# A change to a kernel

A Trainium2 kernel in raw Bass. Each change is traced through the code before it is run; then its result is given, and at the end why.

## The inputs

From the reference program:

~~~python
D_MODEL = 1024
BATCH = 1
SEQ = 128
DEPTH = 1
DEC_BATCH = 1
DEC_SEQ = 512
PAST_LEN = 128
GRID_W = 64
HEAD_DIM = 64
N_HEADS = D_MODEL // 128
N_KV_HEADS = N_HEADS // 4
KV_GROUP = N_HEADS // N_KV_HEADS
ATTN_CH = N_HEADS * HEAD_DIM
KV_CH = N_KV_HEADS * HEAD_DIM
CONV_CH = D_MODEL // 2
CONV_WIDTH = 31
POOL_WINDOWS = (2, 4, 8, 16)
POOL_GROUPS = 4
POOL_CH = D_MODEL // 2
POOL_GROUP_CH = POOL_CH // POOL_GROUPS
FOURIER_HEADS = 4
FOURIER_CH = D_MODEL // 2
FOURIER_HEAD_CH = FOURIER_CH // FOURIER_HEADS
MIX_WIDTH = ATTN_CH + CONV_CH + POOL_CH + FOURIER_CH
IN_COLS = ATTN_CH + 2 * KV_CH + 2 * CONV_CH + POOL_CH + FOURIER_CH
N_EXPERT_GROUPS = 4
EXPERTS_PER_GROUP = 4
N_EXPERTS = N_EXPERT_GROUPS * EXPERTS_PER_GROUP
TOP_K_IN_GROUP = 2
EXPERT_FF = D_MODEL // 4
ROPE_THETA = 10000.0
ROPE_PAIRS_PER_AXIS = HEAD_DIM // 4
Q_BLOCK = 128
EPS = 1e-6
N_MOD = 6
kernel_name = 'hybrid_flow_prefix_trunk_step'
~~~

The reference program's inputs, by name, type and shape:

~~~text
x_prompt: float32 [1, 128, 1024]
x_sample: float32 [1, 512, 1024]
cache_k: float32 [1, 1, 128, 2, 64]
cache_v: float32 [1, 1, 128, 2, 64]
c: float32 [1, 1024]
c_ctx: float32 [1024]
w_ada: float32 [1, 1024, 6144]
b_ada: float32 [1, 6144]
norm_mix: float32 [1, 1024]
norm_ffn: float32 [1, 1024]
w_in: float32 [1, 1024, 2816]
w_out: float32 [1, 2048, 1024]
q_norm: float32 [1, 64]
k_norm: float32 [1, 64]
conv_w: float32 [1, 31, 512]
conv_b: float32 [1, 512]
conv_ln_g: float32 [1, 512]
conv_ln_b: float32 [1, 512]
pool_w: float32 [1, 4, 128, 128]
pool_scale: float32 [1, 512]
router_group_w: float32 [1, 1024, 4]
router_group_b: float32 [1, 4]
router_expert_w: float32 [1, 1024, 16]
router_expert_b: float32 [1, 16]
moe_w_gate: float32 [1, 16, 1024, 256]
moe_w_up: float32 [1, 16, 1024, 256]
moe_w_down: float32 [1, 16, 256, 1024]
final_norm: float32 [1024]
~~~

## The kernel

This version passes the check below. Parts that the changes do not touch are left out, as marked.

~~~python
from contextlib import ExitStack
import numpy as np
import concourse.bass as bass
from concourse import mybir
P = 128
D = 1024
KB = D // P
N_LAT, N_CTX = 512, 128
TOK = N_LAT + N_CTX
TT = TOK // P
LT = N_LAT // P
HEADS, KV, HD = 8, 2, 64
GRP = HEADS // KV
# ... lines 14 to 21 left out
NE, EPG, NG, FF = 16, 4, 4, 256
CH = 256
# ... lines 24 to 32 left out
ROW_C, ROW_NMIX, ROW_NFFN, ROW_FIN, ROW_BADA, ROW_CB, ROW_LG, ROW_LB, ROW_PS = 0, 16, 24, 32, 40, 88, 92, 96, 100
N_ROWS = 104
C_ID, C_DCH, C_DPR, C_EDGE, N_CST = 0, 128, 384, 640, 768
R_U, R_TID, R_TRASH, R_E, R_IOTA, N_RT = 0, 128, 133, 136, 152, 168
N_OV = 10
NTILE = NE + N_OV
Q1 = NE // 2
SETS = 3
def build(nc, x_prompt, x_sample, cache_k, cache_v, c, c_ctx, w_ada, b_ada, norm_mix, norm_ffn, w_in, w_out,
# ... lines 42 to 48 stand in the diff
    ZERO_SLOT = (ADA1 + N_WIN + ADA2 + 3) % NRAW
    RAW = 16512
    HL = RAW + 32768
    XT = HL + 32768
    R1 = XT + 20480
    R2 = R1 + 40960
    L = R2 + 40960
    SM = L + 40960
    place = [SM]
    def at(name, shape, off, dt=f32):
        return nc.alloc_sbuf_tensor_at(name, [P] + shape, dt, offset=off)
    def small(name, shape, dt=f32):
        n = 4
        for s in shape:
            n *= s
        place[0] += (-place[0]) % 32
        t = at(name, shape, place[0], dt)
        place[0] += n
        return t
# ... lines 68 to 112 left out
    g2t = at("g2t", [2, D], L)
# ... lines 114 to 119 left out
    rbias = at("rbias", [20], L + 38176)
    lgT = at("lgT", [TOK], L + 38272)
# ... lines 122 to 124 left out
    zeros = at("zeros", [D], RAW + 8192 * ZERO_SLOT)
    rp = [R2 + 32768]
    def rsmall(name, shape, dt=f32):
        n = 4
        for s in shape:
            n *= s
        t = at(name, shape, rp[0], dt)
        rp[0] += n + (-n) % 32
        assert rp[0] <= R2 + 40960
        return t
    lg, eq, oh = rsmall("lg", [TT, 20]), rsmall("eq", [TT, 4]), rsmall("oh", [TT, 4])
    seen, e_in, oh1, oh2 = rsmall("seen", [TT, 1]), rsmall("e_in", [TT, 4]), rsmall("oh1", [TT, 4]), rsmall("oh2", [TT, 4])
    e2, ge4, eg = rsmall("e2", [TT, 4]), rsmall("ge4", [TT, 4]), rsmall("eg", [TT, NG, EPG])
    gm, m1, m2, gw, pe2, rden2 = (rsmall(n, [TT]) for n in ("gm", "m1", "m2", "gw", "pe2", "rden2"))
    A12, AA = rsmall("A12", [2, TT, NG, EPG]), rsmall("AA", [TT, NG, EPG])
    A1, A2 = A12[:, 0], A12[:, 1]
# ... lines 141 to 147 stand in the diff
    M_SLOT = [R1 + 8192 * n for n in range(5)] + [R2 + 8192 * n for n in range(4)]
    m_raw = [at(f"m_raw{n}", [CHUNK], o) for n, o in enumerate(M_SLOT)]
# ... lines 150 to 152 left out
    d_hi = [at(f"d_hi{q}", [2, D], RAW + 16384 + 8192 * q, f32r) for q in range(2)]
    xt_h = [at(f"xt_h{q}", [KB, P], HL + 16384 + 8192 * q, f32r) for q in range(2)]
# ... lines 155 to 167 stand in the diff
    vec, tapw = small("vec", [N_ROWS]), small("tapw", [TAPS * 4])
    condT = small("condT", [KB, 2])
# ... lines 170 to 176 stand in the diff
    assert place[0] <= 229344, place[0]
    ctx = ExitStack()
    PS = ctx.enter_context(nc.psum_tensor("ps", [P, 4096], f32))
    def pair(n, w=TOK):
        return PS[:, 1024 * n:1024 * n + w]
    def halves(n):
        return PS[:, 1024 * n:1024 * n + 1024].rearrange("p (h x) -> p h x", h=2)[:, :, 0:TOK // 2]
    def bank(n, a=0, b=512):
        return PS[:, 512 * n + a:512 * n + b]
    def sem(name):
        return ctx.enter_context(nc.semaphore(name))
    def sems(names):
        return [sem(n) for n in names.split()]
    tile_moved = [sem(f"tile_moved{t}") for t in range(TT)]
    raw_in = [sem(f"raw_in{s}") for s in range(NRAW)]
    cst_in, rows_in, tabs_in, dft_in, poolw_in, cache_in, out_sent, zlist_in, tiles_in, g1_in, rt_in, arow_in = sems(
        "cst_in rows_in tabs_in dft_in poolw_in cache_in out_sent zlist_in tiles_in g1_in rt_in arow_in")
    dve_chain, pool_chain = sems("dve_chain pool_chain")
    ones_set, rowsT, vec_made, cond_made, sq_made, var_made, rs_raw, xs_made, xT_ps, xn_made = sems(
        "ones_set rowsT vec_made cond_made sq_made var_made rs_raw xs_made xT_ps xn_made")
    ada_used, a1_made, a1T_ps, gain_made, hf_made, hhi_made, hlo_made = sems(
        "ada_used a1_made a1T_ps gain_made hf_made hhi_made hlo_made")
    hi_made, lo_made, lo_early, win_used, pads_set, unit_ps, unit_out, glu_made, conv_made = sems(
        "hi_made lo_made lo_early win_used pads_set unit_ps unit_out glu_made conv_made")
    qk_var, qk_rsraw, qk_made, pooled_made, arow_fin, rows_sent = sems(
        "qk_var qk_rsraw qk_made pooled_made arow_fin rows_sent")
    sums_ps, mean_read, csq_made, fpq_ps, fpq_made, lnv_made, ln_raw, ln_app, silu_z, cmix_hi, cmix_lo = sems(
        "sums_ps mean_read csq_made fpq_ps fpq_made lnv_made ln_raw ln_app silu_z cmix_hi cmix_lo")
    pm_ps, pm_hi, pm_lo, fm_ps, fm_hi, fm_lo = sems("pm_ps pm_hi pm_lo fm_ps fm_hi fm_lo")
    khi_made, klo_made, v1_made, kT_ps, kT_made = sems("khi_made klo_made v1_made kT_ps kT_made")
    kB_set, qs_hi, qs_lo, qb_ps, qb_made, s_ps, mx_made, tail_made, m_made, st_ps, p_made, pv_step, cx_made = sems(
        "kB_set qs_hi qs_lo qb_ps qb_made s_ps mx_made tail_made m_made st_ps p_made pv_step cx_made")
    rd_made, cn_made, am_hi, am_lo = sems("rd_made cn_made am_hi am_lo")
# ... lines 210 to 232 stand in the diff
    N_ROUND = ADA2 // NRAW
    def raw_count(n):
# ... lines 235 to 246 left out
    def raw_set(i):
        return i % SETS if isinstance(i, int) else NE % SETS
    def hi_set(i):
        return i % 2 if isinstance(i, int) else 0
    def xt_set(i):
        return i % 2 if isinstance(i, int) else 0
# ... lines 253 to 275 left out
    def _(sp):
# ... lines 277 to 315 left out
        sp.dma_start(mod_rows, arow[0:2, :]).then_inc(rows_sent, 16)
# ... lines 317 to 320 left out
        for cnd in range(2):
            sp.dma_start(g1t[:, cnd, :], row[cnd, 0].partition_broadcast(P)).then_inc(g1_in, 16)
        for cnd in range(2):
            sp.dma_start(sh2t[:, cnd, :], row[cnd, 1].partition_broadcast(P)).then_inc(tiles_in, 16)
            sp.dma_start(gain2t[:, cnd, :], row[cnd, 2].partition_broadcast(P)).then_inc(tiles_in, 16)
            sp.dma_start(g2t[:, cnd, :], row[cnd, 3].partition_broadcast(P)).then_inc(tiles_in, 16)
# ... lines 327 to 337 left out
        sp.dma_start(iota[:, :], rt_d[:, N_RT:N_RT + P]).then_inc(iota_in, 16)
        for m in range(3):
            load_weights(sp, 0, 0, m)
        for t in range(TT):
            sp.wait_ge(h2_made, t + 1)
            sp.dma_start(h2_rows[t * P:(t + 1) * P, :], h2k[t][:, :]).then_inc(tile_moved[t], 16)
# ... lines 344 to 354 left out
        sp.wait_ge(np_made, 1)
        extra = sp.value_load(npi[0:1, 0:1], min_val=1, max_val=N_OV)
        with sp.Fori(0, extra) as r:
            e = sp.value_load(tile_e[0:1, bass.ds(r + NE, 1)], min_val=0, max_val=NE - 1)
            sp.wait_ge(hid_made[NE % SETS], r + NE // SETS)
            load_weights(sp, e, NE % SETS, 0)
# ... lines 361 to 368 stand in the diff
        for t in range(TT):
            sp.wait_ge(tile_moved[t], 48)
        sp.wait_ge(rows_sent, 16)
        sp.wait_ge(zlist_in, 16)
        sp.wait_ge(out_sent, 32)
    @block.tensor
    def _(pe):
# ... lines 376 to 380 left out
        def transposes():
            for k in range(KB):
# ... lines 383 to 386 left out
                for t in range(TT):
                    tr = pe.transpose(pair(k % 3)[:, t * P:(t + 1) * P], xs[:, t, k * P:(k + 1) * P], idc)
                tr.then_inc(xT_ps, 1)
        def ada_chunk(w, out):
            for k in range(KB):
                mm = pe.matmul(out[0:2, 0:CH], condT[:, k, :], w[:, k * CH:(k + 1) * CH], start=(k == 0), stop=(k == KB - 1))
            mm.then_inc(ada_used, 1)
# ... lines 394 to 410 left out
        for j, (k0, nk, _, cols) in enumerate(W_IN):
# ... lines 412 to 415 left out
            for v in range(2 if j < N_CHAN else TT):
# ... lines 417 to 419 left out
                for k in range(nk):
# ... lines 421 to 423 left out
                    if j < N_CHAN:
# ... lines 425 to 430 left out
                        for c in range(2):
                            tok = slice(c * TOK // 2, (c + 1) * TOK // 2)
                            mm = pe.matmul(out[:, c], wl, hT[:, k, 0, tok], start=False, stop=last)
                    else:
                        tok = slice(v * P, (v + 1) * P)
                        out = bank(UNIT_BANK[u], 0, cols)
                        mm = split_mm(out, hT[:, k0 + k, 0, tok], hT[:, k0 + k, 1, tok], hi[:, k, :], lo[:, k, :], first, last)
                if ends:
                    mm.then_inc(unit_ps, 1)
            if ends:
                unit += 2 if j < N_CHAN else TT
            else:
                mm.then_inc(win_used, 1)
# ... lines 444 to 452 left out
        def over_channels(out, rows):
            for blk in range(4):
                for a, b in ((0, 512), (512, CY)):
                    mm = pe.matmul(out[:, a:b], ones[:, :], rows[:, blk, a:b], start=(blk == 0), stop=(blk == 3))
            return mm
        over_channels(pair(0, CY), cy).then_inc(sums_ps, 1)
# ... lines 459 to 473 left out
        over_channels(pair(0, CY), csq).then_inc(sums_ps, 1)
# ... lines 475 to 484 left out
        for g in range(4):
# ... lines 486 to 493 left out
            pe.matmul(out[:, N_LAT:TOK], pool_wt[:, g, :], pool_u[:, g, 2 * PPAD + N_LAT:2 * PPAD + TOK], start=True, stop=True).then_inc(pm_ps, 1)
        for h in range(4):
            pe.wait_ge(pm_lo, min(h + 2, 4)) if h < 3 else pe.wait_ge(fm_lo, 1)
            out = pair((2 + h) % 3)
            for a, b in ((0, N_LAT), (N_LAT, TOK)):
                pe.matmul(out[:, a:b], cst[:, C_DCH:C_DCH + P], fpq[:, h, 0, a:b], start=True, stop=False)
                mm = pe.matmul(out[:, a:b], cst[:, C_DCH + P:C_DCH + 2 * P], fpq[:, h, 1, a:b], start=False, stop=True)
            mm.then_inc(fm_ps, 1)
# ... lines 502 to 514 left out
        def scores(u, t):
# ... lines 516 to 519 left out
            if u < HEADS:
# ... lines 521 to 525 left out
                for hl in range(2):
                    mm = pe.matmul(bank(n % 2), q, kHL[:, hl, g, 0:512], start=(hl == 0), stop=(hl == 1))
            else:
                g = u - HEADS
                for j in range(GRP):
                    for hl in range(2):
                        mm = pe.matmul(bank(n % 2, j * P, (j + 1) * P), qT[u % 4][:, j * P:(j + 1) * P], kHL[:, hl, g, 640:768], start=(hl == 0), stop=(hl == 1))
            mm.then_inc(s_ps, 1)
# ... lines 534 to 542 left out
        def values(u, kt):
# ... lines 544 to 548 left out
            if u < HEADS:
                o = u % 2
                mm = pe.matmul(out, v1[:, kt, u // GRP, o:o + 2, :].rearrange("p a d -> p (a d)"), pb[n % 6][:, :], start=(kt == 0), stop=(kt == 4))
            else:
                for o in range(2):
                    half = slice(o * 256, (o + 1) * 256)
                    mm = pe.matmul(out[:, half], v1[:, 5, u - HEADS, o:o + 2, :].rearrange("p a d -> p (a d)"), pb[n % 6][:, half], start=True, stop=True)
            mm.then_inc(pv_step, 1)
# ... lines 557 to 575 left out
        for i in range(N_WO):
# ... lines 577 to 580 left out
            for t in range(TT):
# ... lines 582 to 584 left out
                for kk in range(4):
                    m = mixrow(4 * cc + kk)
                    mm = split_mm(bank((5 * n + t) % 8), m[:, 0, tok], m[:, 1, tok], hi[:, kk, :], lo[:, kk, :], i % 4 == 0 and kk == 0, cc == 3 and kk == 3)
                if cc == 3:
                    mm.then_inc(mo_ps, 1)
            if cc < 3:
                mm.then_inc(wo_used, 1)
# ... lines 592 to 598 left out
        for t in range(TT):
# ... lines 600 to 606 left out
            for k in range(KB):
                mm = pe.matmul(bank(6 + t % 2, 0, P)[0:20, :], wr[:, k, :], h2T[t % 2][:, k, :], start=(k == 0), stop=(k == KB - 1))
            mm.then_inc(lgT_ps, 1)
# ... lines 610 to 613 left out
        pe.wait_ge(A_made, 1)
        used = AA[:, :, :, :].rearrange("p t g e -> p (t g e)")
        pe.matmul(bank(1, 0, TT * NE), rt[:, R_U:R_U + P], used, start=True, stop=True)
        pe.matmul(bank(1, 128, 128 + TT * NE), ones[:, :], used, start=True, stop=True).then_inc(rank_ps, 1)
# ... lines 618 to 624 stand in the diff
            if not isinstance(i, int) or i >= 2:
                pe.wait_ge(xt_lo, i)
            out = pair(3 if isinstance(i, int) and i == 1 else 0, D)
            if isinstance(i, int) and i == 0:
                pe.wait_ge(idx_made, 1)
            rows = xg[q][:, :].rearrange("p (c k) -> p k c", k=KB)
# ... lines 631 to 633 left out
        def gate_up(i):
# ... lines 635 to 638 left out
            for k in range(KB):
# ... lines 640 to 642 left out
                mm = pe.matmul(out, xt_l[q][:, k, :], gu_hi[q][:, k, :], start=False, stop=(k == KB - 1))
            mm.then_inc(gu_ps, 1)
# ... lines 645 to 651 left out
        def down(i):
# ... lines 653 to 655 left out
            if not isinstance(i, int) or i >= 1:
                pe.wait_ge(ys_made, i)
            for f in range(2):
                for n in range(2):
                    half = slice(n * 512, (n + 1) * 512)
                    mm = split_mm(bank(6 + n), ht_h[q][:, f, :], ht_l[q][:, f, :], d_hi[q][:, f, half], d_lo[s][:, f, half], f == 0, f == 1)
            mm.then_inc(dn_ps, 1)
# ... lines 663 to 674 left out
        pe.wait_ge(np_made, 1)
        extra = pe.value_load(npi[0:1, 0:1], min_val=1, max_val=N_OV)
# ... lines 677 to 682 left out
    def _(act):
# ... lines 684 to 701 left out
        def ada_row(n):
            act.wait_ge(ada_used, n + 1)
            act.activation(a1row[0:2, n * CH:(n + 1) * CH], bank(6 + n % 2)[0:2, 0:CH], ACT.Copy).then_inc(a1_made, 1)
# ... lines 705 to 715 left out
        def split_hi(j):
# ... lines 717 to 722 left out
            act.activation(w_hi[j % 2][:, :], raw[(ADA1 + j) % NRAW][:, :], ACT.Copy).then_inc(hi_made, 1)
# ... lines 724 to 728 left out
        for k in range(KB):
# ... lines 730 to 732 left out
            for cnd, (a, b) in enumerate(((0, N_LAT), (N_LAT, TOK))):
                act.activation(hf[k % 2][:, a:b], xn[:, k, a:b], ACT.Identity, bias=mods[:, k, cnd:cnd + 1],
                               scale=gain1[:, k, cnd:cnd + 1]).then_inc(hf_made, 1)
            act.wait_ge(hf_made, 2 * k + 2)
            act.activation(hT[:, k, 0, :], hf[k % 2][:, :], ACT.Copy).then_inc(hhi_made, 1)
# ... lines 738 to 745 left out
        for j, (k0, nk, col, cols) in enumerate(W_IN):
            for v in range((2 if j < N_CHAN else TT) if k0 + nk == KB else 0):
# ... lines 748 to 750 left out
                if j in (0, 2, 4, 5):
# ... lines 752 to 754 left out
                    act.activation(dst[:, 2 * edge + N_LAT:2 * edge + TOK], out[:, 1, N_LAT - TOK // 2:TOK // 2], ACT.Copy).then_inc(unit_out, 1)
# ... lines 756 to 760 left out
                elif j in (7, 10):
                    act.activation(qkv[:, v, col:col + cols], out, ACT.Copy).then_inc(unit_out, 1)
                else:
                    act.activation(fu[:, v, :], out, ACT.Copy).then_inc(unit_out, 1)
# ... lines 765 to 768 left out
        def ada_rows(r):
            act.wait_ge(ada_used, ADA1 + (r + 1) * NRAW)
            act.activation(arow[0:2, r * NRAW * CH:(r + 1) * NRAW * CH], pair(2 + r % 2, NRAW * CH)[0:2, :], ACT.Copy).then_inc(a1_made, 1)
# ... lines 772 to 777 left out
        for n in range(8):
            act.wait_ge(fpq_ps, n + 1)
            act.activation(fpq[:, n // 2, n % 2, :], pair((1 + n) % 3), ACT.Copy).then_inc(fpq_made, 1)
# ... lines 781 to 791 left out
        for kt in range(6):
# ... lines 793 to 795 left out
            act.activation(ks[kt % 2][:, 0, :, :, :], ksrc.rearrange("p (j d) -> p j d", j=KV).unsqueeze(2).broadcast_to([P, KV, 2, HD]),
                           ACT.Copy).then_inc(khi_made, 1)
# ... lines 798 to 803 left out
        act.activation(ln_r[:, :], ln_r[:, :], ACT.Exp, scale=-0.5).then_inc(ln_raw, 1)
        for blk in range(4):
# ... lines 806 to 810 left out
            for a, b, o in ((0, N_LAT, 0), (N_LAT, TOK, HALF)):
                act.activation(gate_s[blk % 2][:, a:b], cy[:, blk, a + o:b + o], ACT.Silu, bias=vec[:, ROW_LB + blk:ROW_LB + blk + 1],
                               scale=vec[:, ROW_LG + blk:ROW_LG + blk + 1]).then_inc(silu_z, 1)
            act.wait_ge(silu_z, 2 * blk + 2)
            act.activation(mix1[:, 4 + blk, 0, :], gate_s[blk % 2][:, :], ACT.Copy).then_inc(cmix_hi, 1)
        act.wait_ge(cmix_lo, 4)
        for g in range(4):
            act.wait_ge(pm_ps, g + 1)
            act.activation(mix2[:, 4 + g, 0, :], pair((1 + g) % 3), ACT.Copy, scale=vec[:, ROW_PS + g:ROW_PS + g + 1]).then_inc(pm_hi, 1)
        for h in range(4):
            act.wait_ge(fm_ps, h + 1)
            act.activation(mix2[:, h, 0, :], pair((2 + h) % 3), ACT.Copy).then_inc(fm_hi, 1)
        act.wait_ge(qk_made, 5)
        act.wait_ge(fm_ps, 4)
        for kt in range(6):
            vsrc = cv[:, :] if kt == 0 else qkv[:, kt - 1, 640:768]
            act.activation(v1[:, kt, :, 0:3:2, :], vsrc.rearrange("p (j d) -> p j d", j=KV).unsqueeze(2).broadcast_to([P, KV, 2, HD]),
                           ACT.Copy).then_inc(v1_made, 1)
        def queries_hi(u):
            if u >= 3:
                act.wait_ge(qb_ps, QB.index(("m", u - 3)) + 1)
            act.activation(qs[u % 3][:, :, 0, :], qkv[:, 0:LT, u * HD:(u + 1) * HD], ACT.Copy).then_inc(qs_hi, 1)
        def rows_out(what, u):
            act.wait_ge(qb_ps, QB.index((what, u)) + 1)
            act.activation((qT[u % 4] if what == "q" else qT2[u % 2])[:, :], bank(5), ACT.Copy).then_inc(qb_made, 1)
        def probs(u, kt):
# ... lines 837 to 840 left out
            act.activation(pb[n % 6][:, :], bank(3 + n % 2), ACT.Exp, scale=HD ** -0.5).then_inc(p_made, 1)
        def take_out(u):
            act.wait_ge(pv_step, key_count(u, n_keys(u)))
            if u < HEADS:
# ... lines 845 to 848 left out
                act.activation(dn[a:a + 64, :], bank(6 + u % 2)[b:b + 64, :], ACT.Copy).then_inc(cx_made, 1)
# ... lines 850 to 856 left out
        def attn_hi(e):
            act.wait_ge(cn_made, e + 1)
            if e < 4:
                act.activation(mix1[:, e, 0, 0:N_LAT], cx[:, :], ACT.Copy).then_inc(am_hi, 1)
            else:
                g = e - 4
                act.activation(mix1[:, 2 * g:2 * g + 2, 0, N_LAT:TOK], cx[:, 0:256].rearrange("p (b q) -> p b q", b=2), ACT.Copy).then_inc(am_hi, 1)
        act.wait_ge(zlist_in, 32)
        for u in range(3):
            queries_hi(u)
        act.activation(qc[:, :, 0, :], qkv[:, LT, 0:512].rearrange("p (h d) -> p h d", h=HEADS), ACT.Copy).then_inc(qs_hi, 1)
# ... lines 868 to 890 left out
        def wo_split(i):
# ... lines 892 to 900 left out
            act.activation(w_hi[i % 2][:, :], raw[(WO_FIRST + i) % NRAW][:, :], ACT.Copy).then_inc(wo_hi, 1)
# ... lines 902 to 911 left out
        def gate_up_hi(i, u):
            q, s = hi_set(i), raw_set(i)
            act.wait_ge(m_in[3 * s + u], 16 * set_count(i))
            act.activation(gu_hi[q][:, :, u * FF:(u + 1) * FF], m_raw[3 * s + u][:, :].rearrange("p (k n) -> p k n", k=KB),
                           ACT.Copy).then_inc((g_hi, u_hi)[u], 1)
        def down_hi(i):
            q, s = hi_set(i), raw_set(i)
            act.wait_ge(m_in[3 * s + 2], 16 * set_count(i))
            act.activation(d_hi[q][:, :, :].rearrange("p f n -> p (f n)"), m_raw[3 * s + 2][:, :], ACT.Copy).then_inc(dh_made, 1)
        def logits_out(t):
            act.wait_ge(lgT_ps, t + 1)
            act.activation(lgT[0:20, t * P:(t + 1) * P], bank(6 + t % 2, 0, P)[0:20, :], ACT.Copy).then_inc(lgT_made, 1)
        for t in range(TT):
# ... lines 925 to 927 left out
            act.activation(h2T[t % 2][:, :, :].rearrange("p k n -> p (k n)"), pair(1 + t % 2, D), ACT.Copy).then_inc(h2T_made, 1)
# ... lines 929 to 933 left out
        act.wait_ge(gsub_made, 1)
        act.activation(ge4[:, :, :], ge4[:, :, :], ACT.Exp).then_inc(gexp_made, 1)
        act.wait_ge(gsub_made, 2)
        act.activation(pe2[:, :], pe2[:, :], ACT.Exp).then_inc(gexp_made, 1)
# ... lines 938 to 943 left out
        def tokens_hi(i):
            act.wait_ge(xt_ps, i + 1)
            act.activation(xt_h[xt_set(i)][:, :, :].rearrange("p k n -> p (k n)"), pair(3 if isinstance(i, int) and i == 1 else 0, D), ACT.Copy).then_inc(xt_hi, 1)
# ... lines 947 to 949 left out
        def hidden_hi(i):
            act.wait_ge(ht_ps, i + 1)
            act.activation(ht_h[hi_set(i)][:, :, :].rearrange("p f n -> p (f n)"), bank(4, 0, FF), ACT.Copy).then_inc(ht_hi, 1)
# ... lines 953 to 966 stand in the diff
            silu_gate(i)
            if i + 2 < NE:
# ... lines 969 to 978 left out
        act.wait_ge(np_made, 1)
        extra = act.value_load(npi[0:1, 0:1], min_val=1, max_val=N_OV)
        with act.Fori(0, extra) as r:
# ... lines 982 to 984 left out
            down_hi(r + NE)
            silu_gate(r + NE)
# ... lines 987 to 1000 stand in the diff
            act.activation(ysq[t % 2][:, :], x[:, t, :], ACT.Square, accum_out=ss[:, t:t + 1]).then_inc(sq_made, 1)
            act.wait_ge(var_made, 3 + t)
            act.activation(rs_x[:, t:t + 1], var_x[:, t:t + 1], ACT.Sqrt).then_inc(rs_raw, 1)
    @block.gpsimd
    def _(pool):
        def link(ins, n=[0]):
            ins.then_inc(pool_chain, 1)
            n[0] += 1
            pool.wait_ge(pool_chain, n[0])
        pool.memset(ones[:, :], 1.0).then_inc(ones_set, 1)
        link(pool.memset(zero_i[:, :], 0))
# ... lines 1012 to 1019 left out
        for g, w in enumerate(WINDOWS):
# ... lines 1021 to 1033 left out
            for q, (e, left) in enumerate(((PPAD, True), (PPAD + N_LAT, False), (2 * PPAD + N_LAT, True), (2 * PPAD + TOK, False))):
# ... lines 1035 to 1038 left out
            mid = slice(PPAD, PU - PPAD)
# ... lines 1040 to 1045 left out
        link(pool.memset(kB[HD:P, :, :].bitcast(f32), 0.0))
        link(pool.memset(kB[HD:HD + 2, :, :].bitcast(f32), 1.0))
        pool.memset(v1[:, :, :, 1, :], 1.0).then_inc(kB_set, 1)
# ... lines 1049 to 1055 stand in the diff
            pool.tensor_tensor(w_lo[i % 2][:, :], raw[(WO_FIRST + i) % NRAW][:, :], w_hi[i % 2][:, :].bitcast(f32), SUB).then_inc(wo_lo, 1)
        def gather(i):
            pool.indirect_dma_start(xg[i % 2][:, :], None, h2_rows, bass.IndirectOffsetOnAxis(ap=idx[:, i:i + 1], axis=0)).then_inc(xg_in[i % 2], 16)
# ... lines 1059 to 1088 stand in the diff
            ins.then_inc(dve_chain, 1)
            n[0] += 1
            dve.wait_ge(dve_chain, n[0])
# ... lines 1092 to 1108 left out
        for k in range(KB):
            dve.wait_ge(xT_ps, k + 1)
            dve.tensor_copy(xn[:, k, :], pair(k % 3)).then_inc(xn_made, 1)
# ... lines 1112 to 1114 left out
        dve.scalar_tensor_tensor(out=gain1[:, :, :], in0=mods[:, 8:16, :], scalar=1.0,
                                 in1=vec[:, ROW_NMIX:ROW_NMIX + 8].unsqueeze(2).broadcast_to([P, 8, 2]), op0=ADD, op1=MUL).then_inc(gain_made, 1)
# ... lines 1117 to 1119 left out
        def glu(blk):
            dve.wait_ge(unit_out, 4 * (blk // 2) + 2 + blk % 2 + 1)
            link(dve.tensor_tensor(cu[:, blk, HALF:HALF + N_LAT], cu[:, blk, HALF:HALF + N_LAT], gate_s[blk % 2][:, 0:N_LAT], MUL))
            dve.tensor_tensor(cu[:, blk, 2 * HALF + N_LAT:2 * HALF + TOK], cu[:, blk, 2 * HALF + N_LAT:2 * HALF + TOK],
                              gate_s[blk % 2][:, N_LAT:TOK], MUL).then_inc(glu_made, 1)
# ... lines 1125 to 1201 left out
        dve.tensor_scalar(ln_v[:, :], pair(0, CY), 1.0 / 512, EPS, MUL, ADD).then_inc(lnv_made, 1)
# ... lines 1203 to 1214 left out
        for h in range(4):
            dve.wait_ge(fm_hi, h + 1)
            dve.tensor_tensor(mix2[:, h, 1, :], pair((2 + h) % 3), mix2[:, h, 0, :].bitcast(f32), SUB).then_inc(fm_lo, 1)
# ... lines 1218 to 1308 left out
        for t in range(TT):
            cnd = 0 if t < LT else 1
            link(dve.scalar_tensor_tensor(out=h2k[t][:, :], in0=x[:, t, :], scalar=rs_x[:, t:t + 1], in1=gain2t[:, cnd, :], op0=MUL, op1=MUL))
            dve.tensor_tensor(h2k[t][:, :], h2k[t][:, :], sh2t[:, cnd, :], ADD).then_inc(h2_made, 1)
# ... lines 1313 to 1327 left out
        dve.tensor_tensor(ge4[:, :, :], gl, wide(gm), SUB).then_inc(gsub_made, 1)
# ... lines 1329 to 1335 left out
        link(dve.scalar_tensor_tensor(out=e2[:, :, :], in0=oh1[:, :, :], scalar=-3e38, in1=e_in[:, :, :], op0=MUL, op1=ADD))
        link(dve.tensor_reduce(m2[:, :], e2[:, :, :], AX.X, ALU.max))
        dve.tensor_tensor(pe2[:, :], m2[:, :], m1[:, :], SUB).then_inc(gsub_made, 1)
# ... lines 1339 to 1343 left out
        dve.tensor_tensor(AA[:, :, :, :], A1[:, :, :, :], A2[:, :, :, :], ADD).then_inc(A_made, 1)
        dve.wait_ge(gexp_made, 1)
        link(dve.tensor_reduce(gw[:, :], ge4[:, :, :], AX.X, ADD))
        link(dve.reciprocal(gw[:, :], gw[:, :]))
        dve.wait_ge(gexp_made, 2)
# ... lines 1349 to 1352 left out
        dve.wait_ge(rank_ps, 1)
# ... lines 1354 to 1372 left out
        link(dve.tensor_tensor(ovt[:, :, :], ov_incl.unsqueeze(1).broadcast_to([P, N_OV, NE]),
                               rt[:, R_IOTA:R_IOTA + N_OV].unsqueeze(2).broadcast_to([P, N_OV, NE]), ALU.is_le))
        link(dve.tensor_reduce(ovf[:, :], ovt[:, :, :], AX.X, ADD))
        link(dve.tensor_scalar(ovf[:, :], ovf[:, :], float(NE - 1), None, ALU.min))
        dve.tensor_copy(tile_e[:, NE:NTILE], ovf[:, :])
        dve.memset(tile_e[:, NTILE:NTILE + 2], 0)
        dve.tensor_copy(tile_e[:, 0:NE], rt[:, R_E:R_E + NE]).then_inc(np_made, 1)
        link(dve.tensor_scalar(fl[:, :, :], rank[:, :, :], float(P), None, ALU.is_ge))
        for m in range(2, TT):
            link(dve.scalar_tensor_tensor(out=fl[:, :, :], in0=rank[:, :, :], scalar=float(m * P), in1=fl[:, :, :], op0=ALU.is_ge, op1=ADD))
        link(dve.tensor_tensor(c1[:, :], ov_incl, n_ov[:, :], SUB))
        link(dve.tensor_tensor(c1[:, :], c1[:, :], rt[:, R_E:R_E + NE], SUB))
        link(dve.tensor_scalar(c1[:, :], c1[:, :], float(NE - 1), None, ADD))
        link(dve.tensor_scalar(tile_of[:, :, :], fl[:, :, :], 1.0, None, ALU.is_ge))
        link(dve.tensor_tensor(tile_of[:, :, :], tile_of[:, :, :], c1[:, :].unsqueeze(1).broadcast_to([P, TT, NE]), MUL))
        link(dve.tensor_tensor(tile_of[:, :, :], tile_of[:, :, :], fl[:, :, :], ADD))
        link(dve.tensor_tensor(tile_of[:, :, :], tile_of[:, :, :], rt[:, R_E:R_E + NE].unsqueeze(1).broadcast_to([P, TT, NE]), ADD))
        link(dve.scalar_tensor_tensor(out=lane_of[:, :, :], in0=fl[:, :, :], scalar=float(-P), in1=rank[:, :, :], op0=MUL, op1=ADD))
        for what, where in ((lane, lane_of), (tile, tile_of)):
            for a in range(2):
                chosen = eg[:, :, :, :].rearrange("p t g e -> p t (g e)")
                link(dve.tensor_tensor(chosen, A12[:, a, :, :, :].rearrange("p t g e -> p t (g e)"), where[:, :, :], MUL))
# ... lines 1395 to 1410 stand in the diff
            q, s = hi_set(i), raw_set(i)
            dve.wait_ge((g_hi, u_hi)[u], i + 1)
            dve.tensor_tensor(gu_lo[s][u][:, :, :], m_raw[3 * s + u][:, :].rearrange("p (k n) -> p k n", k=KB),
                              gu_hi[q][:, :, u * FF:(u + 1) * FF].bitcast(f32), SUB).then_inc(gu_split, 1)
        def tokens_lo(i):
            q = xt_set(i)
            dve.wait_ge(xt_hi, i + 1)
            dve.tensor_tensor(xt_l[q][:, :, :].rearrange("p k n -> p (k n)"), pair(3 if isinstance(i, int) and i == 1 else 0, D),
# ... lines 1419 to 1448 left out
        dve.wait_ge(np_made, 1)
        extra = dve.value_load(npi[0:1, 0:1], min_val=1, max_val=N_OV)
        with dve.Fori(0, extra) as r:
# ... lines 1452 to 1454 left out
            hidden(r + NE)
            hidden_lo(r + NE)
# ... lines 1457 to 1465 stand in the diff
            dve.tensor_scalar(var_x[:, col], ss[:, col], 1.0 / D, EPS, MUL, ADD).then_inc(var_made, 1)
            dve.wait_ge(rs_raw, 3 + t)
# ... lines 1468 to 1470 left out
            dve.scalar_tensor_tensor(out=yo[t % 2][:, :], in0=x[:, t, :], scalar=rs_x[:, col], in1=fint[:, :], op0=MUL, op1=MUL).then_inc(yo_made, 1)
# ... lines 1472 to 1478 left out
def constants():
    p = np.arange(P)
    cst = np.zeros((P, N_CST), np.float32)
# ... lines 1482 to 1505 left out
    rope = np.concatenate([np.cos(ang), np.sin(ang)], axis=1).astype(np.float32)
    th = 2 * np.pi * (np.outer(n, n) % N_LAT) / N_LAT
    scale = 1.0 / np.sqrt(N_LAT * P)
    dft = np.concatenate([np.cos(th) * scale, np.sin(th) * scale], axis=1).astype(np.float32)
# ... lines 1510 to 1515 left out
def kernel(**inputs):
# ... lines 1517 to 1523 left out
        arrays[f"in_{name}_dram"] = a
        args.append(nc.dram_tensor(f"in_{name}_dram", a.shape, mybir.dt.from_np(a.dtype), kind="ExternalInput").ap())
# ... lines 1526 to 1532 stand in the diff
    return tuple(r.results[0][f"out_{i}_dram"] for i in range(len(_OUTS)))
~~~

## The check

Each version is built for the chip and then run in the instruction-level simulator with its race detector on. The run must end, and the outputs must be finite and agree with the reference within bounds. A version can fail by a data race, a semaphore race, a deadlock, NaN or inf, wrong values, a read of memory that it has not written, or a refusal by the build. The simulator fills memory that was never written with NaN and refuses most reads of bytes that still belong to an earlier tile. The race detector takes semaphore waits and drains, with what follows from them, as order. Queue order serves between TensorE's matmuls and transposes, except in the row-tile case below; on another engine it does not order a compute instruction's write after an earlier compute instruction's read, whatever the distance. It also counts as data races, when nothing orders them, two engines on one PSUM bank and 32-partition quadrant, reads included; two matmuls from different row tiles of one tiling mode into one bank and quadrant; and two Pool instructions in which different Q7 cores both read or both write the same 16 partitions, the cores being counted from each operand's start partition. A wait on an engine's compute instruction covers its earlier compute instructions. Most reads of SBUF or PSUM bytes last written under another tensor's name are refused, padding included.

## Change 1, to the kernel above

~~~diff
--- before.py
+++ after.py
@@ -42,7 +42,7 @@
           q_norm, k_norm, conv_w, conv_b, conv_ln_g, conv_ln_b, pool_w, pool_scale, router_group_w, router_group_b,
           router_expert_w, router_expert_b, moe_w_gate, moe_w_up, moe_w_down, final_norm,
           cst_d, rt_d, rope_d, dft_d, y_prompt, y_sample, new_k, new_v,
-          mod_rows, h2_rows, y_rows):
+          mod_rows, h2_rows, sum_rows):
     f32, f32r, i32 = mybir.dt.float32, mybir.dt.float32r, mybir.dt.int32
     ALU, ACT, AX = mybir.AluOpType, mybir.ActivationFunctionType, mybir.AxisListType
     MUL, ADD, SUB = ALU.mult, ALU.add, ALU.subtract
@@ -141,7 +141,7 @@
     tot, bt, rank = rsmall("tot", [TT, NE]), rsmall("bt", [TT, NE]), rsmall("rank", [TT, NE])
     fl, lane_of, tile_of, cnt, n_ov = rsmall("fl", [TT, NE]), rsmall("lane_of", [TT, NE]), rsmall("tile_of", [TT, NE]), rsmall("cnt", [NE]), rsmall("n_ov", [NE])
     cum = [rsmall(f"cum{s}", [24]) for s in range(2)]
-    c1, ovt, posf, npf = rsmall("c1", [NE]), rsmall("ovt", [N_OV, NE]), rsmall("posf", [2, TT]), rsmall("npf", [1])
+    c1, ovt, npf = rsmall("c1", [NE]), rsmall("ovt", [N_OV, NE]), rsmall("npf", [1])
     lane, tile, row_no = (rsmall(n, [2, TT]) for n in ("lane", "tile", "row_no"))
     iota, idxf = rsmall("iota", [P]), rsmall("idxf", [NTILE + 1])
     ovf = rsmall("ovf", [N_OV])
@@ -155,13 +155,12 @@
     xt_l = [at(f"xt_l{q}", [KB, P], HL + 20480 + 8192 * q, f32r) for q in range(2)]
     xg = [at(f"xg{q}", [D], L + 12288 + 4096 * q) for q in range(2)]
     lane_hot = at("lane_hot", [2, TT, P], L + 20480)
-    tile_hot = [at(f"tile_hot{s}", [2, TT, NTILE + 1], L + 25600 + 1088 * s) for s in range(2)]
+    tile_hot, slot_rhs = [at("tile_hot", [2, TT, NTILE + 1], L + 33792), at("slot_rhs", [2, TT, 2, NTILE + 1], L + 25600)]
     ys = [at(f"ys{q}", [D], L + 20480 + 4096 * q) for q in range(2)]
     sg, hid = at("sg", [FF], L + 28672), at("hid", [FF], L + 29696)
     ht_h = [at(f"ht_h{q}", [2, P], L + 30720 + 2048 * q, f32r) for q in range(2)]
     ht_l = [at(f"ht_l{q}", [2, P], L + 31744 + 2048 * q, f32r) for q in range(2)]
     ya = [at(f"ya{t}", [D], R1 + 8192 * t) for t in range(TT)]
-    yb = [at(f"yb{t}", [D], R1 + 8192 * t + 4096) for t in range(TT)]
     yo = [at(f"yo{s}", [D], R2 + 4096 * s) for s in range(2)]
     ysq = [at(f"ysq{s}", [D], R2 + 8192 + 4096 * s) for s in range(2)]
     ident, ones = small("ident", [P]), small("ones", [P])
@@ -170,7 +169,8 @@
     mods, gain1 = small("mods", [16, 2]), small("gain1", [KB, 2])
     ss, var_x, rs_x, nw = small("ss", [8]), small("var_x", [8]), small("rs_x", [8]), small("nw", [56])
     ss_qk, rs_qk = small("ss_qk", [50]), small("rs_qk", [50])
-    gates, slots = small("gates", [2, TT]), small("slots", [2, TT], i32)
+    gates, slot_gate = small("gates", [2, TT]), small("slot_gate", [NTILE + 1])
+    gate_c = small("gate_c", [1])
     idx, tile_e = small("idx", [NTILE + 1], i32), small("tile_e", [NTILE + 2], i32)
     idxc = [small(f"idxc{q}", [1], i32) for q in range(2)]
     npi, zero_i, ahead = small("npi", [1], i32), small("zero_i", [1], i32), small("ahead", [8], i32)
@@ -210,23 +210,22 @@
     wo_hi, wo_lo, wo_used, mo_ps, x2_made = sems(
         "wo_hi wo_lo wo_used mo_ps x2_made")
     h2_made, h2T_ps, h2T_made, lgT_ps, lgT_made, lg_ps = sems("h2_made h2T_ps h2T_made lgT_ps lgT_made lg_ps")
-    gsub_made, gexp_made, A_made, rank_ps, slots_made, hot_made, idx_ps, idx_made, np_made, iota_in = sems(
-        "gsub_made gexp_made A_made rank_ps slots_made hot_made idx_ps idx_made np_made iota_in")
+    gsub_made, gexp_made, A_made, rank_ps, hot_made, idx_ps, idx_made, np_made, iota_in = sems(
+        "gsub_made gexp_made A_made rank_ps hot_made idx_ps idx_made np_made iota_in")
     m_in = [sem(f"m_in{n}") for n in range(3 * SETS)]
     hid_made = [sem(f"hid_made{s}") for s in range(SETS)]
     xg_in = [sem(f"xg_in{q}") for q in range(2)]
-    y_sent = [sem(f"y_sent{q}") for q in range(2)]
+    y_added, gate_ready = sems("y_added gate_ready")
     g_hi, u_hi, gu_split, dh_made, dl_made, xt_ps, xt_hi, xt_lo, gu_ps, sg_made, ht_ps, ht_hi, ht_lo, dn_ps, ys_made, idxc_made = sems(
         "g_hi u_hi gu_split dh_made dl_made xt_ps xt_hi xt_lo gu_ps sg_made ht_ps ht_hi ht_lo dn_ps ys_made idxc_made")
-    ya_in = [sem(f"ya_in{t}") for t in range(TT)]
-    ya_scaled, y_made, x3_made, yo_made = sems("ya_scaled y_made x3_made yo_made")
+    x3_made, yo_made = sems("x3_made yo_made")
+    sum_in = [sem(f"sum_in{t}") for t in range(TT)]
     wa = w_ada[0].rearrange("(k p) n -> p k n", p=P)
     wi = w_in[0].rearrange("(k p) n -> p k n", p=P)
     wo = w_out[0].rearrange("(k p) n -> p k n", p=P)
     w_g = moe_w_gate[0].rearrange("e (p k) n -> p e k n", p=P)
     w_u = moe_w_up[0].rearrange("e (p k) n -> p e k n", p=P)
     w_d = moe_w_down[0].rearrange("e (f p) n -> p e f n", p=P)
-    y_slots = y_rows.rearrange("(p s) n -> p s n", s=NTILE)
     A2_FIRST = ADA1 + N_WIN
     WO_FIRST = A2_FIRST + ADA2
     N_WO = 8
@@ -361,8 +360,9 @@
             load_weights(sp, e, NE % SETS, 1)
             sp.wait_ge(dn_ps, r + NE)
             load_weights(sp, e, NE % SETS, 2)
-        sp.wait_ge(y_sent[0], 16 * Q1)
-        sp.wait_ge(y_sent[1], extra * 16 + 16 * Q1)
+        sp.wait_ge(y_added, extra * 16 + 16 * NE)
+        for t in range(TT):
+            sp.dma_start(ya[t][:, :], sum_rows[t * P:(t + 1) * P, :]).then_inc(sum_in[t], 16)
         for t in range(TT):
             sp.wait_ge(yo_made, t + 1)
             sp.dma_start(y_sample[0, t * P:(t + 1) * P, :] if t < LT else y_prompt[0], yo[t % 2][:, :]).then_inc(tile_moved[t], 16)
@@ -618,7 +618,7 @@
         pe.wait_ge(hot_made, 1)
         for n in range(2 * TT):
             a, t = n // TT, n % TT
-            mm = pe.matmul(bank(0, 0, NTILE + 1), lane_hot[:, a, t, :], tile_hot[1][:, a, t, :], start=(n == 0), stop=(n == 2 * TT - 1))
+            mm = pe.matmul(bank(0, 0, 2 * NTILE + 2), lane_hot[:, a, t, :], slot_rhs[:, a, t, :, :].rearrange("p w n -> p (w n)"), start=(n == 0), stop=(n == 2 * TT - 1))
         mm.then_inc(idx_ps, 1)
         def tokens(i, q, count):
             pe.wait_ge(xg_in[q], count)
@@ -953,14 +953,11 @@
         def out_rows(i):
             q = i % 2 if isinstance(i, int) else 1
             act.wait_ge(dn_ps, i + 1)
+            if not isinstance(i, int) or i >= 2:
+                act.wait_ge(y_added, i * 16 - 16)
             if not isinstance(i, int):
-                act.wait_ge(y_sent[1], i * 16 - 16 * (NE - 1 - (Q1 - 1)))
-            elif i >= 2:
-                act.wait_ge(y_sent[q], 16 * (i // 2))
-            act.activation(ys[q][:, :], pair(3, D), ACT.Copy).then_inc(ys_made, 1)
-            act.wait_ge(ys_made, i + 1)
-            at_i = slice(i, i + 1) if isinstance(i, int) else bass.ds(i, 1)
-            act.dma_start(y_slots[:, at_i, :].rearrange("p a n -> p (a n)"), ys[q][:, :]).then_inc(y_sent[q], 16)
+                act.wait_ge(gate_ready, i - (NE - 2))
+            act.activation(ys[q][:, :], pair(3, D), ACT.Copy, scale=slot_gate[:, i:i + 1] if isinstance(i, int) else gate_c[:, :]).then_inc(ys_made, 1)
         tokens_hi(0)
         tokens_hi(1)
         for i in range(NE):
@@ -987,14 +984,7 @@
             hidden_hi(r + NE)
             tokens_hi(r + (NE + 1))
         out_rows(extra + (NE - 1))
-        def scale_first(t):
-            act.wait_ge(ya_in[t], 32)
-            act.activation(ya[t][:, :], ya[t][:, :], ACT.Copy, scale=gates[:, 0, t:t + 1]).then_inc(ya_scaled, 1)
-        scale_first(0)
-        scale_first(1)
         for t in range(TT):
-            if t + 2 < TT:
-                scale_first(t + 2)
             act.wait_ge(x3_made, t + 1)
             if t >= 2:
                 act.wait_ge(sq_made, 2 * TT + t - 1)
@@ -1049,7 +1039,7 @@
         pool.wait_ge(ada_used, ADA1 + ADA2)
         link(pool.memset(zeros[:, :], 0.0))
         pool.dma_start(h2_rows[TOK:TOK + P, :], zeros[:, :]).then_inc(zlist_in, 16)
-        pool.dma_start(y_slots[:, NE:NTILE, :], zeros[:, :].unsqueeze(1).broadcast_to([P, N_OV, D])).then_inc(zlist_in, 16)
+        pool.dma_start(sum_rows.rearrange("(s p) n -> p s n", p=P), zeros[:, :].unsqueeze(1).broadcast_to([P, TT + 1, D])).then_inc(zlist_in, 16)
         pool.wait_ge(am_lo, 6)
         for i in range(N_WO):
             pool.wait_ge(wo_hi, i + 1)
@@ -1059,30 +1049,47 @@
         pool.wait_ge(zlist_in, 32)
         for t in range(TT):
             pool.wait_ge(tile_moved[t], 32)
-        pool.wait_ge(slots_made, 1)
         pool.wait_ge(idx_made, 1)
+        def add_rows(i):
+            pool.wait_ge(ys_made, i + 1)
+            if i >= 1:
+                pool.wait_ge(y_added, 16 * i)
+            pool.indirect_dma_start(sum_rows, bass.IndirectOffsetOnAxis(ap=idx[:, i:i + 1], axis=0), ys[i % 2][:, :], None, compute_op=ADD).then_inc(y_added, 16)
         for i in range(NE + 1):
+            if i >= 5:
+                add_rows(i - 5)
             if i >= 2:
                 pool.wait_ge(xt_ps, i - 1)
             gather(i)
+        for i in range(NE - 4, NE - 1):
+            add_rows(i)
         pool.wait_ge(np_made, 1)
         extra = pool.value_load(npi[0:1, 0:1], min_val=1, max_val=N_OV)
+        def last_gate(i):
+            pool.wait_ge(ys_made, i)
+            pool.tensor_tensor(ahead[:, 4:5], zero_i[:, 0:1], zero_i[:, 0:1], ADD)
+            pool.tensor_copy(gate_c[:, :], slot_gate[:, bass.ds(i, 1)]).then_inc(gate_ready, 1)
+        def add_last(i):
+            pool.wait_ge(ys_made, i + 1)
+            pool.tensor_tensor(ahead[:, 5:6], zero_i[:, 0:1], zero_i[:, 0:1], ADD)
+            pool.wait_ge(y_added, i * 16)
+            pool.tensor_tensor(ahead[:, 3:4], zero_i[:, 0:1], zero_i[:, 0:1], ADD)
+            pool.indirect_dma_start(sum_rows, bass.IndirectOffsetOnAxis(ap=idxc[1][:, 0:1], axis=0), ys[1][:, :], None, compute_op=ADD).then_inc(y_added, 16)
         with pool.Fori(0, extra) as r:
+            last_gate(r + (NE - 1))
+            pool.tensor_copy(idxc[1][:, :], idx[:, bass.ds(r + (NE - 1), 1)]).then_inc(idxc_made, 1)
             pool.wait_ge(xt_ps, r + (NE + 1))
             pool.tensor_tensor(ahead[:, 6:7], zero_i[:, 0:1], zero_i[:, 0:1], ADD)
-            pool.tensor_copy(idxc[1][:, :], idx[:, bass.ds(r + (NE + 1), 1)]).then_inc(idxc_made, 1)
-            pool.wait_ge(idxc_made, r + 1)
+            pool.tensor_copy(idxc[0][:, :], idx[:, bass.ds(r + (NE + 1), 1)]).then_inc(idxc_made, 1)
+            pool.wait_ge(idxc_made, r * 2 + 2)
             pool.tensor_tensor(ahead[:, 7:8], zero_i[:, 0:1], zero_i[:, 0:1], ADD)
-            pool.indirect_dma_start(xg[0][:, :], None, h2_rows, bass.IndirectOffsetOnAxis(ap=idxc[1][:, 0:1], axis=0)).then_inc(xg_in[0], 16)
-        pool.wait_ge(y_sent[0], 16 * Q1)
-        pool.wait_ge(y_sent[1], extra * 16 + 16 * Q1)
-        pool.tensor_tensor(idxc[0][:, :], idx[:, 0:1], idx[:, 0:1], ADD).then_inc(idxc_made, 1)
-        for t in range(TT):
-            for a, y in ((0, ya), (1, yb)):
-                pool.indirect_dma_start(y[t][:, :], None, y_rows, bass.IndirectOffsetOnAxis(ap=slots[:, a, t:t + 1], axis=0)).then_inc(ya_in[t], 16)
-        for t in range(TT):
-            pool.wait_ge(y_made, t + 1)
-            pool.tensor_tensor(x[:, t, :], x[:, t, :], ya[t][:, :], ADD).then_inc(x3_made, 1)
+            pool.indirect_dma_start(xg[0][:, :], None, h2_rows, bass.IndirectOffsetOnAxis(ap=idxc[0][:, 0:1], axis=0)).then_inc(xg_in[0], 16)
+            add_last(r + (NE - 1))
+        last_gate(extra + (NE - 1))
+        pool.tensor_copy(idxc[1][:, :], idx[:, bass.ds(extra + (NE - 1), 1)]).then_inc(idxc_made, 1)
+        pool.wait_ge(idxc_made, extra * 2 + 1)
+        pool.tensor_tensor(ahead[:, 2:3], zero_i[:, 0:1], zero_i[:, 0:1], ADD)
+        add_last(extra + (NE - 1))
     @block.vector
     def _(dve):
         def link(ins, n=[0]):
@@ -1395,16 +1402,17 @@
                 link(dve.tensor_reduce(what[:, a, :], chosen, AX.X, ADD))
         flat_of = lambda v: v[:, :, :].rearrange("p a t -> p (a t)")
         link(dve.tensor_tensor(row_no[:, :, :], rt[:, R_TID:R_TID + TT].unsqueeze(1).broadcast_to([P, 2, TT]), lane[:, :, :], SUB))
-        hot = [t[:, :, :, :].rearrange("p a t n -> p (a t) n") for t in tile_hot]
+        hot = tile_hot[:, :, :, :].rearrange("p a t n -> p (a t) n")
+        rhs = slot_rhs[:, :, :, :, :].rearrange("p a t w n -> p w (a t) n")
         dve.wait_ge(iota_in, 16)
-        link(dve.tensor_tensor(hot[0], iota[:, 0:NTILE + 1].unsqueeze(1).broadcast_to([P, 2 * TT, NTILE + 1]),
+        link(dve.tensor_tensor(hot, iota[:, 0:NTILE + 1].unsqueeze(1).broadcast_to([P, 2 * TT, NTILE + 1]),
                                flat_of(tile).unsqueeze(2).broadcast_to([P, 2 * TT, NTILE + 1]), ALU.is_equal))
-        dve.tensor_tensor(hot[1], hot[0], flat_of(row_no).unsqueeze(2).broadcast_to([P, 2 * TT, NTILE + 1]), MUL)
+        dve.tensor_tensor(rhs[:, 0], hot, flat_of(row_no).unsqueeze(2).broadcast_to([P, 2 * TT, NTILE + 1]), MUL)
+        dve.tensor_tensor(rhs[:, 1], hot, flat_of(gates).unsqueeze(2).broadcast_to([P, 2 * TT, NTILE + 1]), MUL)
         dve.tensor_tensor(lane_hot[:, :, :, :].rearrange("p a t n -> p (a t) n"), iota[:, :].unsqueeze(1).broadcast_to([P, 2 * TT, P]),
                           flat_of(lane).unsqueeze(2).broadcast_to([P, 2 * TT, P]), ALU.is_equal).then_inc(hot_made, 1)
-        link(dve.scalar_tensor_tensor(out=posf[:, :, :], in0=lane[:, :, :], scalar=float(NTILE), in1=tile[:, :, :], op0=MUL, op1=ADD))
-        dve.tensor_copy(slots[:, :, :], posf[:, :, :]).then_inc(slots_made, 1)
         dve.wait_ge(idx_ps, 1)
+        dve.tensor_copy(slot_gate[:, :], bank(0, NTILE + 1, 2 * NTILE + 2))
         link(dve.tensor_scalar(idxf[:, :], bank(0, 0, NTILE + 1), rt[:, R_TRASH:R_TRASH + 1], None, ADD))
         dve.tensor_copy(idx[:, :], idxf[:, :]).then_inc(idx_made, 1)
         def gate_up_lo(i, u):
@@ -1457,9 +1465,9 @@
             tokens_lo(r + (NE + 1))
         def combine(t):
             cnd = 0 if t < LT else 1
-            dve.wait_ge(ya_scaled, t + 1)
-            link(dve.scalar_tensor_tensor(out=ya[t][:, :], in0=yb[t][:, :], scalar=gates[:, 1, t:t + 1], in1=ya[t][:, :], op0=MUL, op1=ADD))
-            dve.tensor_tensor(ya[t][:, :], ya[t][:, :], g2t[:, cnd, :], MUL).then_inc(y_made, 1)
+            dve.wait_ge(sum_in[t], 16)
+            link(dve.tensor_tensor(ya[t][:, :], ya[t][:, :], g2t[:, cnd, :], MUL))
+            dve.tensor_tensor(x[:, t, :], x[:, t, :], ya[t][:, :], ADD).then_inc(x3_made, 1)
         def finish(t):
             col = slice(t, t + 1)
             dve.wait_ge(sq_made, 2 * TT + t + 1)
@@ -1526,7 +1534,7 @@
     for i, shape in enumerate(_OUTS):
         args.append(nc.dram_tensor(f"out_{i}_dram", shape, mybir.dt.float32, kind="ExternalOutput").ap())
     for name, shape, dt in (("mod_rows", (2, 4 * D), mybir.dt.float32), ("h2_rows", (TOK + P, D), mybir.dt.float32),
-                            ("y_rows", (P * NTILE, D), mybir.dt.float32)):
+                            ("sum_rows", (TOK + P, D), mybir.dt.float32)):
         args.append(nc.dram_tensor(name, shape, dt, kind="Internal").ap())
     build(nc, *args)
     r = _run(nc, [arrays], core_ids=[0])
~~~

### Trace

1. Hunks in order.
 - `y_rows` becomes `sum_rows`, Internal, (TOK+P, D) = 768 rows.
 - `posf`, `yb`, `slots`, `slots_made`, `y_sent`, `ya_in`, `ya_scaled` and `y_made` go.
 - `tile_hot` becomes one tensor at L+33792. `slot_rhs` [2,TT,2,27] sits at L+25600. `slot_gate` [27] and `gate_c` [1] are new.
 - Semaphores `y_added`, `gate_ready` and `sum_in[t]` are new.
 - SP waits for all adds, then loads `ya[t]`.
 - The PE index matmul widens to 54 columns of bank 0.
 - ACT `out_rows` scales by the gate, with new waits and no store.
 - Pool zeroes `sum_rows`, accumulates rows with `compute_op=ADD`, and its Fori body is rebuilt.
 - DVE builds both halves of `slot_rhs`, copies out `slot_gate`, and does the whole of `combine`.

2. Space. `lane_hot` is 2·5·128·4 = 5120 bytes, L+20480 to 25600. `slot_rhs` is 2·5·2·27·4 = 2160 bytes, ending at L+27760, below `sg` at 28672. `tile_hot` is 1080 bytes, L+33792 to 34872. `ht_l[1]` is at 31744+2048 = 33792, so the two overlap. Is that harmful? `tile_hot` is read only by the two DVE multiplies before `hot_made`. DVE then waits `idx_ps`, which PE raises after `hot_made`, so those reads precede any `ht_l[1]` write. `ht_l[1]` is written afresh before its use. The owners of L+33792 before that include left-out lines, on which nothing is concluded. The small area loses 40 bytes of `slots` and gains about 112 plus padding for the gates; its total cannot be formed from the print.

3. Index and gate matmul. The output is `bank(0, 0, 54)`, 216 bytes, one bank, with one start and one stop over ten matmuls. The moving operand merges w and n, which are contiguous. Columns 0..26 give the index and 27..53 the gate, matching `bank(0, NTILE + 1, 2 * NTILE + 2)`. An empty lane gets gate 0. `slot_gate` is written before the linked `idxf`, and `idx_made` follows. PE waits `idx_made` before tokens(0), so ACT's read after `dn_ps` is covered, and Pool waits `idx_made` itself. `gates` is made in left-out DVE lines; later `link` waits cover earlier instructions.

4. `sum_rows` zeroing. The view has s = 6 = TT+1, and the broadcast source is [P,6,D]. Pool waits `zlist_in` 32 before any add. Two users of one row are separate tiles, and every add i waits `y_added` ≥ 16·i, so read-modify-writes are serial. The DMA page of the Trainium skill asks for exactly that wait between accumulates on the same bytes, and the accumulate is issued from GpSimd, as it requires. Within one tile, real tokens are distinct; empty lanes get the `R_TRASH` value, whose table is in left-out lines.

5. Static adds. The gather loop issues add 0 at i=5, up to add 11 at i=16; the next loop issues 12, 13 and 14. ACT `out_rows(i)` for i ≤ 14 uses `ys[i % 2]`, last read by add i−2. It waits `i * 16 - 16`: at i=2 that is 16, covering add 0; at i=14 it is 208, covering adds 0..12. Reuse at distance two is therefore covered. Progress: add(i−5) needs tile i−5, whose gather was issued five trips earlier, so no cycle shows there.

6. Dynamic part: does the same wait suffice? `q = i % 2 if isinstance(i, int) else 1`, so every dynamic tile uses `ys[1]`. `extra` is at least 1. Pool performs `add_last(15)` in trip 0 and `add_last(extra + 15)` after the loop, and SP's total `extra * 16 + 16 * NE` matches 16+extra adds. So tiles 15 and 16 are both dynamic at the minimum, and both write `ys[1]`.

7. Tile 15: ACT waits `y_added` ≥ 224, adds 0..13. The previous reader of `ys[1]` was add 13, so this is covered. Tile 16: ACT waits 16·16−16 = 240, adds 0..14. The previous reader of `ys[1]` is add 15, which brings the count to 256. The wait is one add short. The removed wait was `i * 16 - 128` on `y_sent[1]`, 128 at i=16, eight stores including tile 15; it did cover that distance of one.

8. Can another wait close it? `gate_ready` ≥ 16−14 = 2 is raised by `last_gate(16)`. Pool reaches that after issuing add 15, but `last_gate` waits only `ys_made` ≥ 16, the write that add 15 reads. Issue is not completion for a DMA. `dn_ps` ≥ 17 comes from PE, whose `down(16)` waits `ys_made` 16; the printed chain through gather 17, `xt_ps` and `hid_made` never includes `y_added` ≥ 256. The waits for 256 are in `add_last(16)`, after `ys_made` ≥ 17 (after the write in question), and in SP's end. Hence add 15's read of `ys[1]` and ACT's `out_rows(16)` write of `ys[1]` have no order. With larger `extra` each later trip repeats it: i=17 waits 256 while add 16 needs 272.

9. `idxc[1]` has the same shape. Trip 1, or the tail, does `pool.tensor_copy(idxc[1][:, :], ...)` with no wait for the completion of add 15, whose offsets are `idxc[1]`. In the old body the rewrite followed `xt_ps` ≥ r+17, so the previous gather had landed. Whether offsets count as read at issue or in flight, the Trainium skill does not say; this is secondary. `idxc[0]` is still guarded by `xt_ps`. `gate_c` is rewritten after `ys_made` ≥ i, so ACT's prior read is over.

10. Counts and progress. `idxc_made` rises twice per trip, the waits are 2r+2 and then 2·extra+1, and both agree. `gate_ready` at tile 15 is 1, raised once `ys_made` reaches 15, and ACT needs no later Pool work for it. No deadlock shows.

11. The tail. SP loads `ya[t]` after all adds; every tile's `m_raw` reads precede its `dn_ps`, hence its add, so R1 is free. `combine` links the first multiply, then writes `x` and raises `x3_made`; ACT waits that. Each `sum_in[t]` has one DMA. Values are sound: gate·row sums equal the old combination up to rounding.

12. Forecast. The build, indices, gates and counts appear right. The fault met is the reuse of `ys[1]` by consecutive dynamic tiles: add 15 may still be reading while ACT writes tile 16, and since `extra` ≥ 1 this arises in every run, with no ordering on any schedule. A race detector that goes by waits should report it; wrong values would need the DMA to be late in fact. The forecast is a data race.

Verdict before the run: it fails with a data race (chance of passing: 8 in 100).

### Result

The version failed with a data race.

~~~text
RaceCondition: Single-core race (core 0)
WRITE(idxc1_239) without proper synchronization with prior op READ(idxc1_239) that updates y_added to 256, but this WRITE only waited on y_added >= 240.
Prior Instruction I-5497 :  PL DMACopy out=[dt.float32@sum_rows_set:[[1024, 768], [1, 1024]]] in=[dt.float32@ys1_204_set:[[1024, 128], [1, 1024]], dt.int32@idxc1_239_set:[[1, 128], [1, 1]], R[Pool_last_index_5495]] queue=qPoolDynamic mode=Copy oob_is_err=True cce_op=AluOpType.add single_packet=False ant_dge_precooked=False  update:S[y_added]+=16
Current Instruction I-5509 :  PL TensorCopy out=[dt.int32@idxc1_239_set:[[1, 128], [1, 1]]] in=[dt.int32@idx_236_set:R[Pool_tmp_5510][[27, 128], [1, 1]]]  update:S[idxc_made]++1
~~~

## Trying a fix

Step 9 found this: `idxc1_239` is `idxc[1]`; add 15, which brings `y_added` to 256, reads it, and the rewrite holds only 240. Both `idxc[1]` rewrites follow `last_gate(i)`, so a wait for 16·i there serves. `out_rows` needs the same count for step 8's `ys[1]`.

~~~diff
--- before.py
+++ after.py
@@ -954,8 +954,9 @@
             q = i % 2 if isinstance(i, int) else 1
             act.wait_ge(dn_ps, i + 1)
-            if not isinstance(i, int) or i >= 2:
+            if not isinstance(i, int):
+                act.wait_ge(y_added, i * 16)
+                act.wait_ge(gate_ready, i - (NE - 2))
+            elif i >= 2:
                 act.wait_ge(y_added, i * 16 - 16)
-            if not isinstance(i, int):
-                act.wait_ge(gate_ready, i - (NE - 2))
             act.activation(ys[q][:, :], pair(3, D), ACT.Copy, scale=slot_gate[:, i:i + 1] if isinstance(i, int) else gate_c[:, :]).then_inc(ys_made, 1)
         tokens_hi(0)
@@ -1069,4 +1070,6 @@
             pool.wait_ge(ys_made, i)
             pool.tensor_tensor(ahead[:, 4:5], zero_i[:, 0:1], zero_i[:, 0:1], ADD)
+            pool.wait_ge(y_added, i * 16)
+            pool.tensor_tensor(ahead[:, 1:2], zero_i[:, 0:1], zero_i[:, 0:1], ADD)
             pool.tensor_copy(gate_c[:, :], slot_gate[:, bass.ds(i, 1)]).then_inc(gate_ready, 1)
         def add_last(i):
~~~

Before tile i both `idxc[1]` and `ys[1]` now wait for adds 0..i-1. Add i-1 is issued before `last_gate(i)` and needs only `ys_made` ≥ i, which `out_rows(i - 1)` supplies, so no cycle appears. No count changes, and `ahead` column 1 has no other printed user. The remaining risk is a fault in the tail that the stop at 256 hid, or a left-out line; a pass is likely. Chance of passing: 84 in 100.

The patched version passed the check.

The run confirms that the patched version passes the check; it was not run on a chip. The patch cures both reuses, though neither hunk was tested alone. It over-orders a little: tile 15 waits for add 14 where 13 sufficed, and the gate copy now waits for the previous add. The forecast's "needs only `ys_made` ≥ i" is false: `add_last` also waits `y_added`, and in the loop `xt_ps` and `idxc_made` precede it.

## Why change 1 failed

The rule that decides the case is the message's: an indirect DMA's offsets count as read until that DMA's own increment, and its issue ends nothing. `ys_made` ≥ i covers the write that precedes the add, not the add itself.

Before the change `idxc[1]` served a gather, whose landing PE waited for before it raised `xt_ps`. The data tile `ys[1]` falls under the same rule as to issue: the DMA's issue does not end its read. Whether a chip reads offsets late is not settled here, so harm from the offset pair is unclear.

The trace in hindsight. The forecast was right, but its leading cause was not the pair reported. Step 12 says "The fault met is the reuse of `ys[1]`"; the message names `idxc1_239`. Step 9 had that pair, "no wait for the completion of add 15", and set it aside with "this is secondary". Its open doubt is settled for the checker: offsets are a read that ends at `y_added` 256.

Steps 6 to 8 recount correctly, except for step 8's list of the waits for 256: SP's end waits for at least 272, and with `extra` ≥ 2 `out_rows(17)` also waits for 256. Neither orders the write of tile 16. That second fault was not run by itself and is absent from the patched version, whose `act.wait_ge(y_added, i * 16)` gives 256 at tile 16; on a chip it is a real hazard, since issue is not completion. Steps 2, 3 and 4 leaned on left-out lines in part.

To carry over. When an indirect DMA is added or changes its role, find for its offset tile as well as its data tile what orders the next rewrite after that DMA's completion, such as a wait on its own semaphore, or a wait on something that itself waited for it, as `xt_ps` did for the gather.
